# A change to a kernel

A Trainium2 kernel in raw Bass. Each change is traced through the code before it is run; then its result is given, and at the end why.

## The inputs

From the reference program:

~~~python
D_MODEL = 1024
BATCH = 1
SEQ = 512
DEPTH = 1
CHUNK = 64
D_MLSTM = D_MODEL // 2
D_POOL = D_MODEL - D_MLSTM
N_HEADS = 4
HEAD_DIM = D_MLSTM // N_HEADS
CONV_WIDTH = 4
POOL_WINDOWS = (2, 4, 8, 16)
N_POOL_GROUPS = len(POOL_WINDOWS)
POOL_GROUP_DIM = D_POOL // N_POOL_GROUPS
N_EXPERT_GROUPS = 4
EXPERTS_PER_GROUP = 8
N_EXPERTS = N_EXPERT_GROUPS * EXPERTS_PER_GROUP
TOP_K = 2
D_EXPERT = D_MODEL // 2
MOE_BLOCK = 128
EPS = 1e-6
COL_U = 0
COL_V = COL_U + D_MLSTM
COL_O = COL_V + D_MLSTM
COL_I = COL_O + D_MLSTM
COL_F = COL_I + N_HEADS
COL_P = COL_F + N_HEADS
IN_COLS = COL_P + D_POOL
DEPTH_2 = 2
N_A = DEPTH_2 // 2
N_B = DEPTH_2 - N_A
CHUNK_2 = 128
D_GATE = D_MODEL
N_GROUPS = 8
GROUP_DIM = D_GATE // N_GROUPS
N_HEADS_2 = 8
HEAD_DIM_2 = 64
V_DIM = 2 * HEAD_DIM_2
QK_WIDTH = N_HEADS_2 * 2 * HEAD_DIM_2
V_WIDTH = N_HEADS_2 * V_DIM
Q_BLOCK = 128
D_FF = int(math.ceil(8 * D_MODEL / 3 / 256) * 256)
_drawn_inputs = setup_inputs
def setup_inputs(seed=0):
    out = dict(first_inputs(seed))
    for name, value in second_inputs(seed + 1).items():
        if name != "x":
            out[name + "_2"] = value
    return out
def setup_inputs(seed=0):
    import zlib
    import numpy as np
    out = dict(_drawn_inputs(seed))
    spreads = {}
    factors = {'b_igate': 200.0,
     'b_router_group': 3.08,
     'b_router_expert': 2.745,
     'b_norm_2': 3.422,
     'b_lambda_2': 5.873,
     'b_subln_2': 3.441}
    for name, (base, spread) in spreads.items():
        noise = np.random.default_rng([zlib.crc32(name.encode()), seed]).standard_normal(out[name].shape)
        drawn = base * np.exp(spread * noise) if base else spread * noise
        out[name] = jnp.asarray(drawn.astype(out[name].dtype))
    for name, factor in factors.items():
        out[name] = (out[name] * factor).astype(out[name].dtype)
    return out
~~~

## The kernel

This version passes the check below. Parts that the changes do not touch are left out, as marked.

~~~python
from contextlib import ExitStack
import collections
import math
import concourse.bass as bass
from concourse import mybir
F32 = mybir.dt.float32
F32R = mybir.dt.float32r
BF16 = mybir.dt.bfloat16
I32 = mybir.dt.int32
ALU = mybir.AluOpType
ACT = mybir.ActivationFunctionType
AX = mybir.AxisListType.X
P = 128
D = 1024
T = 512
TB = 4
KC = 8
NE = 32
DE = 512
CAP = 128
NOVF = 7
NBLK = NE + NOVF
# ... lines 23 to 39 left out
    def up(self):
        self.n += 1
        return self.sem, 1
    def now(self):
        return self.sem, self.n
class Ring:
    def __init__(self, S, banks):
        self.S, self.banks, self.groups, self.counts = S, banks, {}, {}
# ... lines 48 to 50 left out
    def plan(self, name, n, freed="bank_act", full="mm", on=None, start=0):
        for i in range(start, start + n):
            values = []
            for sem in (full, freed):
                self.counts[sem] = self.counts.get(sem, 0) + 1
                values += [sem, self.counts[sem]]
            turn = self.turn if on is None else on
            z = self.kept[name, i] if (name, i) in self.kept else turn.popleft()
            self.groups[name, i] = values + [z, self.last[z]]
            self.last[z] = (name, i)
            if (name, i) not in self.kept:
                turn.append(z)
    def back(self, name, i=0):
        self.turn.append(self.kept[name, i])
    def bank(self, name, i=0):
        return self.banks[self.groups[name, i][4]]
    def full(self, name, i=0):
        g = self.groups[name, i]
        return self.S(g[0]), g[1]
    def done(self, name, i=0):
        g = self.groups[name, i]
        return self.S(g[2]), g[3]
    def fill(self, name, i=0):
        return self.S(self.groups[name, i][0]), 1
    def free(self, name, i=0):
        return self.S(self.groups[name, i][2]), 1
    def claim(self, e, name, i=0):
        before = self.groups[name, i][5]
        if before is not None:
            e.wait_ge(*self.done(*before))
        return self.bank(name, i)
class Stream:
    def __init__(self, S):
        self.S, self.items, self.w, self.ends, self.index = S, [], [], {}, {}
# ... lines 85 to 99 left out
    def add(self, name, ap, a, b, gain=None):
# ... lines 101 to 131 left out
    def high(self, e, upto):
        while self.n_hi < min(upto, len(self.w)):
# ... lines 134 to 140 left out
            if gain is None:
                for c in (slice(0, n // 2), slice(n // 2, n)):
                    e.activation(hi[:, c], raw[:, c], ACT.Copy).then_inc(self.S("w_hi"), 1)
# ... lines 144 to 150 left out
    def low(self, e, upto):
        while self.n_lo < min(upto, len(self.w)):
# ... lines 153 to 156 left out
            for h, c in enumerate((slice(0, n // 2), slice(n // 2, n))):
                e.wait_ge(self.S("w_hi"), 2 * j + h + 1)
                if gain is None:
                    e.tensor_tensor(lo[:, c], raw[:, c], hi[:, c].bitcast(F32), ALU.subtract).then_inc(self.S("w_lo"), 1)
# ... lines 161 to 176 left out
def program(nc, g, out):
    ctx = ExitStack()
    with ctx:
        scope = [ctx]
        where = {}
        def sb(name, shape, dt=F32):
            t = scope[-1].enter_context(nc.sbuf_tensor(name, shape, dt))
            where[name] = nc.sbuf_base - math.prod(shape[1:]) * (2 if dt == BF16 else 4)
            return t
# ... lines 186 to 191 left out
        S = Sems(nc, ctx)
        R = Ring(S, [ctx.enter_context(nc.psum_tensor(f"ps{i}", [P, 512], F32)) for i in range(8)])
        W = Stream(S)
        def stt(e, o, x, s, y, o1, o2):
            return e.scalar_tensor_tensor(out=o, in0=x, scalar=s, in1=y, op0=o1, op1=o2)
        def mm(e, o, l, r, start, stop):
            return e.matmul(o, l, r, start=start, stop=stop, skip_group_check=True)
# ... lines 199 to 202 left out
        X = sb("X", [P, TB, D])
        XN = sb("XN", [P, TB, D])
# ... lines 205 to 209 left out
        small = sb("small", [P, 64])
# ... lines 211 to 215 left out
        DST = sb("DST", [P, NBLK], I32)
        CT = sb("CT", [1, 8], I32)
        TOK = sb("TOK", [P, NBLK], I32)
# ... lines 219 to 231 left out
        GA, S2 = sb("GA", [P, D]), sb("S2", [P, D])
        EG = sb("EG", [P, 2560])
        G2 = EG[:, 1280:1280 + D]
# ... lines 235 to 237 left out
        hT1 = [sb("hT1h", [P, KC, T], F32R), sb("hT1l", [P, KC, T], F32R)]
        UC = [XN[:, 0, 0:512], XN[:, 0, 512:1024], XN[:, 1, 0:512], XN[:, 1, 512:1024]]
        SO = [XN[:, 2, 0:512], XN[:, 2, 512:1024], XN[:, 3, 0:512], XN[:, 3, 512:1024]]
# ... lines 241 to 250 left out
        QK = [[sb(f"QK{z}{i}", [P, T]) for i in range(2)] for z in range(2)]
# ... lines 252 to 264 left out
        LG = sb("LG", [P, TB, 36])
        CI = sb("CI", [P, 275], I32)
        CJ = sb("CJ", [P, 275])
        ID = sb("ID", [P, 2, 8])
        ST_ = sb("SX", [P, 16, TB])
        W4 = sb("W4", [P, TB, 4])
# ... lines 271 to 274 left out
        AA = sb("AA", [P, TB, 32], BF16)
        ZS = sb("ZS", [P, 2, TB * 32])
        W64 = sb("W64", [P, 2, TB * 32])
        NO = sb("NO", [P, 5, 32])
        SF = sb("SF", [P, 3, 8], I32)
        IDI = sb("IDI", [P, 2, 8], I32)
# ... lines 281 to 287 stand in the diff
        pop()
        pop()
        W.raw.append(sb("raw3", [P, SLOT]))
        for i in range(2, 4):
            W.hi.append(sb(f"whi{i}", [P, SLOT], F32R))
# ... lines 293 to 308 left out
        UT = sb("UT", [P, KC, T])
        hT2 = [sb("hT2h", [P, KC, T], F32R), sb("hT2l", [P, KC, T], F32R)]
# ... lines 311 to 314 left out
        Y2 = [[XN[:, 2 * tb + k, :] for k in range(2)] for tb in range(2)]
# ... lines 316 to 319 left out
        hT3 = [sb("hT3h", [P, KC, T], F32R), sb("hT3l", [P, KC, T], F32R)]
        AT = [sb("ATh", [P, 8, T], F32R), sb("ATl", [P, 8, T], F32R)]
        pop()
        push()
        QO = sb("QO", [P, 8, T])
        KF = sb("KF", [P, 8, T])
        hT4 = [sb("hT4h", [P, KC, T], F32R), sb("hT4l", [P, KC, T], F32R)]
        O2 = sb("O2", [P, T])
# ... lines 328 to 330 left out
        hT5 = [sb("hT5h", [P, KC, T], F32R), sb("hT5l", [P, KC, T], F32R)]
        AT5 = [sb("AT5h", [P, 8, T], F32R), sb("AT5l", [P, 8, T], F32R)]
# ... lines 333 to 414 left out
        A_, V_ = "bank_act", "bank_vec"
# ... lines 416 to 435 left out
        R.plan("tf0", 1, V_, on=six, start=6)
        R.plan("tf0", 1, V_, on=seven, start=7)
# ... lines 438 to 459 left out
        R.plan("ada3", 2, XA, "mm_x", misc)
# ... lines 461 to 466 left out
        R.plan("ada4", 2, XV, "mm_x", sums)
        R.turn.remove(2)
        R.turn.remove(3)
        R.plan("wo0", TB, V_, on=four)
        W.ends[W.index["wo"][1]] = R.full("wo0", 3)
        for name in ("wo1.0", "rb", "wo1.1", "tx0", "wo1.2", "tx1", "lg0", "lg1", "wo1.3", "tx2", "tx3", "lg2", "lg3"):
            if name[:2] == "tx":
                R.plan(f"{name}.0", 1, A_)
                R.plan(f"{name}.1", 1, V_)
            else:
                R.plan(name, 1, V_)
        for i in range(2):
# ... lines 479 to 484 stand in the diff
        for n in range(NE):
            if n > 0:
                R.plan(f"et{n - 1}", 1, V_)
            R.plan(f"eg{n}", 1, A_)
            W.mid(W.index[f"eg{n}"][0])
# ... lines 490 to 494 left out
            if n + 1 < NE:
                R.plan(f"x{n + 1}", 2, V_)
            R.plan(f"eu{n}", 1, V_)
            W.mid(W.index[f"eu{n}"][0])
            W.ends[W.index[f"eu{n}"][1]] = R.full(f"eu{n}")
        R.plan(f"et{NE - 1}", 1, V_)
# ... lines 501 to 503 left out
        R.plan("jn", 2 * TB, V_)
        R.plan("tf1", 8, V_)
# ... lines 506 to 509 left out
        for name, gi in GORDER:
            R.plan(f"{name}.{gi // 2}.{gi % 2}", 1, A_ if name == "gu" else V_)
        for i in range(4):
            W.ends[W.index["gu"][i]] = R.full(f"gu.{i}.1")
        for h in range(2):
            n_plan(f"go{h}", "go", W.index["go"][2 * h:2 * h + 2], V_)
        def ffn_plan(l):
            R.plan(f"tf{2 if l == 0 else 4}", 8, V_)
            ng = nd = 0
            for f0, fn in FG:
                for f in range(0, fn, 2):
                    R.plan(f"fg{l}.{ng}", 2, A_)
                    W.ends[W.index[f"fg{l}"][ng]] = R.full(f"fg{l}.{ng}", 1)
                    R.plan(f"fu{l}.{ng}", 2, V_)
                    W.ends[W.index[f"fu{l}"][ng]] = R.full(f"fu{l}.{ng}", 1)
                    ng += 1
                for h in range(2):
                    js = W.index[f"fd{l}"][nd:nd + 2]
                    if nd < 10:
                        n_plan(f"fd{l}.{f0}.{h}", "fd", js, V_)
# ... lines 530 to 576 left out
        R.turn = collections.deque(sorted(R.turn, key=lambda z: (z == late, z in turned or z in sums)))
# ... lines 578 to 594 left out
        def rms_act(e, c, tb):
            e.activation(XN[:, tb, :], X[:, tb, :], ACT.Square, scale=D ** -0.5, accum_out=small[:, tb:tb + 1]).then_inc(
# ... lines 597 to 605 left out
        def normalize_vec(e, c, *tbs):
            for tb in tbs or range(TB):
                e.wait_ge(S("rstd"), 4 * c + tb + 1)
                e.tensor_scalar(XN[:, tb, :], X[:, tb, :], small[:, 8 + tb:9 + tb], None, ALU.mult).then_inc(S("xn"), 1)
        norm_of = [0, None, 4, 5, 6]
        def features_pe(e, c, lo=0, hi=KC):
            for kc in range(lo, hi):
                b = R.claim(e, f"tf{c}", kc)
                for tb in range(TB):
                    if kc == 0:
                        e.wait_ge(S("xn"), 4 * norm_of[c] + tb + 1)
# ... lines 617 to 623 left out
        def late_features_pe(e, c):
# ... lines 625 to 632 left out
            def rows(tb):
                return S("xn"), SECOND[tb] if c == 1 else 4 * norm_of[c] + tb + 1
            for tb in range(3):
                e.wait_ge(*rows(tb))
# ... lines 637 to 649 left out
        def features_act(e, c, hT, gain):
            for kc in range(KC):
                e.wait_ge(*R.full(f"tf{c}", kc))
                scale = 1.0 if gain is None else gain(kc)
# ... lines 654 to 811 left out
        def ada5_pe(e, *halves):
            for i in halves:
                c, h = i // 2, i % 2
                if h == 0:
                    e.wait_ge(S(f"early{c}"), 32)
                if c == 0:
                    R.claim(e, "ada5", h)
                m = mm(e, R.bank("ada5", h)[:, :], sc[:, c:c + 1].broadcast_to([P, P]), PART5[c][:, h * 512:(h + 1) * 512], c == 0, c == 7)
                if c == 7:
                    m.then_inc(*R.fill("ada5", h))
# ... lines 822 to 875 left out
        def pool_pe(e, gi):
            b = R.claim(e, "pw", gi)
            e.wait_ge(S("pool_in"), gi + 1)
            mm(e, b[:, :], WQ[:, 2, gi, :], CY[gi % 2], True, True).then_inc(*R.fill("pw", gi))
# ... lines 880 to 898 left out
        def first_pe(e):
# ... lines 900 to 911 left out
            e.wait_ge(S("c_pool"), 1)
# ... lines 913 to 942 left out
            e.wait_ge(S("c_pool"), 3)
# ... lines 944 to 977 left out
            def columns(j, k):
# ... lines 979 to 981 left out
                for c in (2 * k, 2 * k + 1):
                    at = c if j == 4 else 8 + c
                    i = mm(e, b[:, at:at + 1], acc[j % 2][:, c * P:(c + 1) * P], onesf[:, 0:1], True, True)
# ... lines 985 to 992 left out
            def bias(kc):
                i = mm(e, rb[:, 0:36], onesf[:, :], WSH[:, kc, :], kc == 0, kc == KC - 1)
# ... lines 995 to 997 left out
            turn_x1_pe(e, 0)
            rows_wo_pe(e, 2)
            turn_x1_pe(e, 1)
            rows_wo_pe(e, 3, lambda kc: logits_pe(e, kc // 4, (2 * kc % 8, 2 * kc % 8 + 1)))
            turn_x1_pe(e, 2)
# ... lines 1003 to 1011 stand in the diff
            for tb in range(TB):
                for s in range(tb + 1):
                    mm(e, b[:, tb * 32:(tb + 1) * 32], tri[:, :] if s == tb else oneb[:, :], AA[:, s, :], s == 0, s == tb)
# ... lines 1015 to 1029 stand in the diff
            for q, j in enumerate(W.index["wo"][2:4]):
                w = W.parts(j)
                for k in range(4):
                    kc = 4 * (1 - q) + k
                    if tb == 0 and k % 2 == 0:
                        e.wait_ge(*W.half(j, k // 2))
# ... lines 1036 to 1040 left out
        def turn_x1_pe(e, tb):
            e.wait_ge(S("x1"), 4 + tb + 1)
            for half in range(2):
                b = R.claim(e, f"tx{tb}.{half}")
                for k in range(4):
                    kc = 4 * half + k
                    i = e.transpose(b[:, k * P:(k + 1) * P], X[:, tb, kc * P:(kc + 1) * P], ident[:, :])
                i.then_inc(*R.fill(f"tx{tb}.{half}"))
        def logits_pe(e, tb, kcs=range(KC)):
# ... lines 1050 to 1053 left out
            for kc in kcs:
                if kc % 4 == 0:
                    e.wait_ge(*R.done(f"tx{tb}.{kc // 4}"))
                i = mm(e, R.bank(f"lg{tb}")[:, 0:36], XF[tb % 2][:, kc, :], WG[:, kc, :], kc == 0, kc == KC - 1)
            if kcs[-1] == KC - 1:
                i.then_inc(*R.fill(f"lg{tb}"))
        def first_act(e, own):
            e.dma_start(CR[:, :], g["c"].rearrange("a (r p) -> (a r) p", p=P)).then_inc(S("cr"), 16)
            for tb in range(TB):
                e.dma_start(X[:, tb, :], g["x"][0, tb * P:(tb + 1) * P, :]).then_inc(S(f"x_in{tb}"), 16)
            e.wait_ge(S("c_vec"), 2)
            e.activation(small[:, 60:61], epst[:, 0:1], ACT.Silu).then_inc(*own.up())
# ... lines 1066 to 1078 left out
            for j in range(2):
                e.activation(WIh[0][:, :, 32 * j:32 * j + 4], WIF[:, :, 4 * j:4 * j + 4], ACT.Copy).then_inc(S("wif_hi"), 1)
# ... lines 1081 to 1092 left out
            def query(h):
# ... lines 1094 to 1096 left out
                e.activation(QK[h % 2][0][:, :], R.bank(f"mq{h}")[:, :], ACT.Copy, scale=float(P) ** -0.5).then_inc(*R.free(f"mq{h}"))
# ... lines 1098 to 1108 left out
            def skip(h):
                e.wait_ge(*R.full(f"mk{h}"))
                e.activation(UC[h], UC[h], ACT.Copy, scale=col("sk", h)).then_inc(S("uc_skip"), 1)
# ... lines 1112 to 1124 left out
            e.activation(RW[2], RW[2], ACT.Exp, scale=-1.0).then_inc(*own.up())
# ... lines 1126 to 1135 left out
            e.activation(E2[:, :, :], RMC[:, 16:32].rearrange("p (a c) -> p a c", a=TB), ACT.Exp, scale=2.0).then_inc(S("e2"), 1)
# ... lines 1137 to 1139 left out
            e.dma_start(y_d.rearrange("(p a) (b n) -> p (a b) n", p=P, n=256),
                        ZR[:, :].unsqueeze(1).broadcast_to([P, 32, 256])).then_inc(S("y_zero"), 16)
# ... lines 1142 to 1167 left out
            for tb in range(TB):
                e.wait_ge(*R.full("v", tb))
                e.activation(VN[:, tb, :, 0:P], R.bank("v", tb)[:, :].rearrange("p (a c) -> p a c", a=4), ACT.Copy).then_inc(
                    *R.free("v", tb))
            for gi in range(4):
                e.wait_ge(*R.done("pw", gi))
                e.activation(hT1[0][:, 4 + gi, :], PT[:, gi, 16:528], ACT.Copy).then_inc(S("mix_hi"), 1)
            W.high(e, W.index["wo"][1] + 1)
            def squares(h):
                for i in range(2):
                    e.wait_ge(*R.full(f"su{h}", i))
                    for k in range(2):
                        tb = 2 * i + k
                        e.activation(QK[h // 2][h % 2][:, tb * P:(tb + 1) * P], R.bank(f"su{h}", i)[:, k * (P + 1):k * (P + 1) + P],
                                     ACT.Square, scale=P ** -0.5, accum_out=HS[:, h, 0, tb:tb + 1]).then_inc(S("h_sq"), 1)
            def mix_high(h):
                e.wait_ge(S("hh"), h + 1)
                e.activation(hT1[0][:, h, :], UC[h], ACT.Copy).then_inc(S("mix_hi"), 1)
            squares(0)
            squares(1)
            e.dma_start(G2, g["norm2_g"].partition_broadcast(P).rearrange("p a d -> p (a d)")).then_inc(S("g2"), 16)
# ... lines 1189 to 1196 left out
            e.activation(small[:, 60:61], epst[:, 0:1], ACT.Exp).then_inc(*own.up())
            def turned(tb):
# ... lines 1199 to 1201 left out
                e.activation(XF[tb % 2][:, 0:4, :], R.bank(f"tx{tb}.0")[:, :].rearrange("p (c n) -> p c n", c=4),
                             ACT.Copy).then_inc(*R.free(f"tx{tb}.0"))
# ... lines 1204 to 1206 left out
            mean_square(0)
            turned(0)
            mean_square(1)
            turned(1)
            mean_square(2)
# ... lines 1212 to 1221 stand in the diff
            e.memset(epst[:, 0:1], EPS).then_inc(S("c_vec"), 1)
            e.memset(epst[:, 1:2], -0.5).then_inc(S("c_vec"), 1)
            e.memset(oneb[:, :], 1.0).then_inc(S("c_vec"), 1)
            for a in AR:
                e.memset(a[:, :].bitcast(F32), 0.0).then_inc(S("c_vec"), 1)
# ... lines 1227 to 1237 left out
            stt(e, modc[:, 8:16], R.bank("ada1")[:, 0:8], 1.0, VT[:, vec["n1"]:vec["n1"] + 8], ALU.add, ALU.mult).then_inc(
# ... lines 1239 to 1245 left out
            for j in range(2):
                s = slice(32 * j, 32 * j + 4)
                e.wait_ge(S("wif_hi"), j + 1)
                e.tensor_tensor(WIh[1][:, :, s], WIF[:, :, 4 * j:4 * j + 4], WIh[0][:, :, s].bitcast(F32),
                                ALU.subtract).then_inc(S("wif_lo"), 1)
            def conv(cb):
# ... lines 1252 to 1256 left out
                for t in range(3):
                    e.wait_ge(*own.now())
                    i = stt(e, cy[:, 3 - t:512], UC[cb][:, 0:509 + t], col("cw", 4 * t + cb), cy[:, 3 - t:512], ALU.mult, ALU.add)
# ... lines 1260 to 1268 left out
            def masked(h):
                e.wait_ge(*R.full(f"mM{h}"))
                if h == 0:
                    e.wait_ge(S("c_pool"), 2)
                else:
                    e.wait_ge(S("ee"), h)
                e.tensor_tensor(tmpT[0][:, :].rearrange("p (a c) -> p a c", a=4),
                                R.bank(f"mM{h}")[:, :].rearrange("p (a c) -> p a c", a=4),
                                neg[:, :].unsqueeze(1).broadcast_to([P, 4, P]), ALU.add).then_inc(S("dg"), 1)
# ... lines 1278 to 1283 left out
            def pooled(gi):
# ... lines 1285 to 1294 left out
                e.tensor_tensor(pw, pw, PT[:, gi, 16:528], ALU.subtract).then_inc(S("pool_in"), 1)
# ... lines 1296 to 1312 left out
            e.wait_ge(S("c_pool"), 5)
# ... lines 1314 to 1318 left out
            stt(e, RW[1], RW[1], 0.0, RW[2], ALU.min, ALU.subtract).then_inc(*own.up())
# ... lines 1320 to 1324 left out
            e.tensor_tensor(RW[0], RW[0], RW[3], ALU.subtract).then_inc(S("gate_r"), 1)
# ... lines 1326 to 1328 left out
            stt(e, RW[3], RW[3], -1.0, RW[2], ALU.mult, ALU.subtract).then_inc(S("gate_m"), 1)
# ... lines 1330 to 1370 left out
            def mix_low(c, x, k):
                e.wait_ge(S("mix_hi"), k)
                e.tensor_tensor(hT1[1][:, c, :], x, hT1[0][:, c, :].bitcast(F32), ALU.subtract).then_inc(S("mix_lo"), 1)
            def scaled(h):
                ms, dd, x, rs = (HS[:, h, k, :] for k in range(4))
                for i in range(2):
                    den = R.bank(f"su{h}", i)[:, 0:258].rearrange("p (a c) -> p a c", a=2)[:, :, P:P + 1]
                    e.wait_ge(S("h_sq"), 4 * h + 2 * i + 2)
                    e.tensor_copy(x[:, 2 * i:2 * i + 2].unsqueeze(2), den).then_inc(*own.up())
# ... lines 1380 to 1386 left out
                stt(e, x, dd, EPS, ms, ALU.mult, ALU.add).then_inc(S("h_var"), 1)
# ... lines 1388 to 1390 left out
                for i in range(2):
                    num = R.bank(f"su{h}", i)[:, 0:258].rearrange("p (a c) -> p a c", a=2)[:, :, 0:P]
                    e.tensor_tensor(tmpT[h % 2][:, 2 * P * i:2 * P * (i + 1)].rearrange("p (a c) -> p a c", a=2), num,
                                    rs[:, 2 * i:2 * i + 2].unsqueeze(2).broadcast_to([P, 2, P]), ALU.mult).then_inc(*R.free(f"su{h}", i))
            def finish(h):
                e.wait_ge(*R.full(f"bk{h}"))
                e.wait_ge(S("uc_skip"), h + 1)
                stt(e, UC[h], R.bank(f"bk{h}")[:, :], col("mn", h), UC[h], ALU.mult, ALU.add).then_inc(*R.free(f"bk{h}"))
# ... lines 1399 to 1417 left out
            def joined(name, i, n, hs):
# ... lines 1419 to 1424 left out
                e.tensor_tensor(X[:, n % 4, hs], X[:, n % 4, hs], t, ALU.add).then_inc(S("x1"), 1)
# ... lines 1426 to 1431 left out
            def rows(tb):
                e.wait_ge(S("rstd"), 4 + tb + 1)
                stt(e, XN[:, tb, :], X[:, tb, :], small[:, 8 + tb:9 + tb], G2[:, :], ALU.mult, ALU.mult).then_inc(*own.up())
                e.wait_ge(*own.now())
                e.tensor_tensor(XN[:, tb, :], XN[:, tb, :], S2[:, :], ALU.add).then_inc(S("xn"), 1)
            def logit(tb):
# ... lines 1438 to 1440 left out
                stt(e, LG[:, tb, :], R.bank(f"lg{tb}")[:, 0:36], small[:, 8 + tb:9 + tb], RB[:, :], ALU.mult, ALU.add).then_inc(
# ... lines 1442 to 1447 left out
            stt(e, GC[:, 0:8], b[:, 0:8], 1.0, VT[:, vec["n2"]:vec["n2"] + 8], ALU.add, ALU.mult).then_inc(*own.up())
# ... lines 1449 to 1454 left out
            for i, w in ((1, WSH), (0, WG)):
                e.tensor_tensor(w[:, :, :], WR[:, :, :], GC[:, 8 * i:8 * i + 8].unsqueeze(2).broadcast_to([P, KC, 36]), ALU.mult).then_inc(
# ... lines 1457 to 1459 left out
            for k in range(2):
                ks = slice(k * 512, (k + 1) * 512)
                e.wait_ge(*R.full("ada4", k))
                e.wait_ge(S("g2"), 16)
                stt(e, G2[:, ks], R.bank("ada4", k)[:, :], 1.0, G2[:, ks], ALU.add, ALU.mult).then_inc(*R.free("ada4", k))
            e.wait_ge(S("c_pool"), 12)
            e.tensor_copy(CJ[:, :], CI[:, :]).then_inc(*own.up())
            e.tensor_scalar(IDI[:, 1, :], CI[:, 267:275], 31, None, ALU.bitwise_and).then_inc(*own.up())
            e.tensor_scalar(IDI[:, 0, :], CI[:, 267:275], 2047 - 31, None, ALU.bitwise_and).then_inc(*own.up())
            e.wait_ge(*own.now())
            e.tensor_copy(ID[:, :, :], IDI[:, :, :]).then_inc(*own.up())
# ... lines 1471 to 1475 left out
            rows(0)
            joined("wo1.2", 0, 6, hs)
            turned(1)
            rows(1)
            logit(0)
            logit(1)
            rows(2)
            joined("wo1.3", 0, 7, hs)
# ... lines 1484 to 1490 stand in the diff
            def bc(x, n):
                return x.unsqueeze(2).broadcast_to([P, TB, n])
            def bt(x, n):
                return x.unsqueeze(1).broadcast_to([P, TB, n])
            def sx(i):
                return ST_[:, i, :]
            EJ, EB = CJ[:, 36:68], CJ[:, 68:100]
            gl = LG[:, :, 0:4]
            e.memset(NO[:, 4, :], 0.0).then_inc(*own.up())
            e.wait_ge(*R.done("lg3"))
            e.tensor_reduce(sx(0), gl, AX, ALU.max).then_inc(*own.up())
            e.wait_ge(*own.now())
            e.tensor_tensor(W4[:, :, :], gl, bc(sx(0), 4), ALU.is_equal).then_inc(*own.up())
            e.wait_ge(*own.now())
            e.tensor_tensor(W4[:, :, :], W4[:, :, :], bt(CJ[:, 0:4], 4), ALU.mult).then_inc(*own.up())
            e.wait_ge(*own.now())
            e.tensor_reduce(sx(1), W4[:, :, :], AX, ALU.max).then_inc(*own.up())
            e.wait_ge(*own.now())
            e.tensor_tensor(OG[:, :, :], W4[:, :, :], bc(sx(1), 4), ALU.not_equal).then_inc(*own.up())
            e.wait_ge(*own.now())
            for tb in range(TB):
                stt(e, LE[:, tb, :].rearrange("p (a c) -> p a c", a=4), OG[:, tb, :].unsqueeze(2).broadcast_to([P, 4, 8]), -BIG,
                    LG[:, tb, 4:36].rearrange("p (a c) -> p a c", a=4), ALU.mult, ALU.add).then_inc(*own.up())
            e.wait_ge(*own.now())
            for k in range(2):
                e.tensor_reduce(sx(4 + k), LE[:, :, :], AX, ALU.max).then_inc(*own.up())
                e.wait_ge(*own.now())
                e.tensor_tensor(W32[:, :, :], LE[:, :, :], bc(sx(4 + k), 32), ALU.is_equal).then_inc(*own.up())
                e.wait_ge(*own.now())
                e.tensor_tensor(W32[:, :, :], W32[:, :, :], bt(CJ[:, 4:36], 32), ALU.mult).then_inc(*own.up())
                e.wait_ge(*own.now())
                e.tensor_reduce(sx(6), W32[:, :, :], AX, ALU.max).then_inc(*own.up())
                e.wait_ge(*own.now())
                e.tensor_tensor(OH[:, k, :, :], W32[:, :, :], bc(sx(6), 32), ALU.is_equal).then_inc(*own.up())
                e.wait_ge(*own.now())
                if k == 0:
# ... lines 1527 to 1535 stand in the diff
            e.wait_ge(*R.full("rk"))
            CN = R.bank("rk")[:, 128:160]
# ... lines 1538 to 1544 stand in the diff
            e.wait_ge(*own.now())
            e.tensor_tensor_scan(NO[:, 1, :], NO[:, 0, :], NO[:, 4, :], 0.0, ALU.add, ALU.add).then_inc(*own.up())
            e.wait_ge(*own.now())
            e.tensor_tensor(NO[:, 2, :], NO[:, 1, :], NO[:, 0, :], ALU.subtract).then_inc(*own.up())
            e.wait_ge(*own.now())
            e.tensor_scalar(NO[:, 3, :], NO[:, 2, :], float(CAP), float((NE - 1) * CAP), ALU.mult, ALU.add).then_inc(*own.up())
            e.wait_ge(*own.now())
            e.tensor_tensor(NO[:, 3, :], NO[:, 3, :], EB, ALU.subtract).then_inc(*own.up())
            e.wait_ge(*own.now())
            stt(e, ZZ[1], RKp, float(CAP), bt(NO[:, 3, :], 32), ALU.is_ge, ALU.mult).then_inc(*R.free("rk"))
# ... lines 1555 to 1557 left out
            e.tensor_tensor(W64[:, :, :], OH[:, :, :, :].rearrange("p k t n -> p k (t n)"),
                            ZS[:, 0, :].unsqueeze(1).broadcast_to([P, 2, TB * 32]), ALU.mult).then_inc(*own.up())
            e.wait_ge(*own.now())
            SLT, SROW, SBLK = (SF[:, i, :] for i in range(3))
            e.tensor_reduce(SLT, W64[:, :, :].rearrange("p k (t n) -> p (k t) n", t=TB), AX, ALU.max).then_inc(*own.up())
            e.wait_ge(*own.now())
# ... lines 1564 to 1581 stand in the diff
            e.wait_ge(*own.now())
# ... lines 1583 to 1599 stand in the diff
            e.tensor_tensor(IE[:, :, :], NO[0:1, 1, :].unsqueeze(1).broadcast_to([1, NOVF, 32]), n_of, ALU.is_gt).then_inc(*own.up())
            e.tensor_tensor(IF_[:, :, :], NO[0:1, 2, :].unsqueeze(1).broadcast_to([1, NOVF, 32]), n_of, ALU.is_le).then_inc(*own.up())
            e.tensor_scalar(CV[:, 7:8], NO[0:1, 1, 31:32], -1.0, float(NOVF), ALU.mult, ALU.add).then_inc(*own.up())
            e.wait_ge(*own.now())
            e.tensor_tensor(IE[:, :, :], IE[:, :, :], IF_[:, :, :], ALU.mult).then_inc(*own.up())
            e.wait_ge(*own.now())
            e.tensor_tensor(IE[:, :, :], IE[:, :, :], EJ[0:1, :].unsqueeze(1).broadcast_to([1, NOVF, 32]), ALU.mult).then_inc(*own.up())
# ... lines 1607 to 1610 left out
        def first_pool(e, own):
            e.memset(ident[:, :], 0.0).then_inc(*own.up())
            e.wait_ge(*own.now())
            e.affine_select(out=ident[:, :], in_=ident[:, :], compare_op=ALU.not_equal, fill=1.0, base=0,
                            pattern=[[-1, P]], channel_multiplier=1).then_inc(S("c_pool"), 1)
# ... lines 1616 to 1619 left out
            e.affine_select(out=neg[:, :], in_=neg[:, :], compare_op=ALU.is_ge, fill=-BIG, base=0,
                            pattern=[[1, P]], channel_multiplier=-1).then_inc(S("c_pool"), 1)
# ... lines 1622 to 1624 left out
            e.affine_select(out=sv, in_=sv, compare_op=ALU.not_equal, fill=1.0, base=0,
                            pattern=[[1, 4], [0, P]], channel_multiplier=-1).then_inc(S("c_pool"), 1)
# ... lines 1627 to 1629 left out
            e.affine_select(out=tri[:, :], in_=tri[:, :], compare_op=ALU.is_gt, fill=0.0, base=0,
                            pattern=[[1, P]], channel_multiplier=-1).then_inc(S("c_pool"), 1)
            e.iota(RI[:, :], pattern=[[1, 16]], base=1, channel_multiplier=0).then_inc(S("c_pool"), 1)
# ... lines 1633 to 1659 left out
            for h in range(4):
                e.wait_ge(S("h_var"), h + 1)
                e.tensor_tensor(HS[:, h, 3, :], HS[:, h, 2, :], epst[:, 1:2].broadcast_to([P, TB]), ALU.pow).then_inc(S("h_root"), 1)
            e.wait_ge(S("hh"), 4)
            e.iota(CI[:, 0:4], pattern=[[-1, 4]], base=4, channel_multiplier=0).then_inc(S("c_pool"), 1)
            e.iota(CI[:, 4:36], pattern=[[-1, 32]], base=32, channel_multiplier=0).then_inc(S("c_pool"), 1)
            e.iota(CI[:, 36:68], pattern=[[1, 32]], base=0, channel_multiplier=0).then_inc(S("c_pool"), 1)
# ... lines 1667 to 1673 stand in the diff
            rms_pool(e, own, 1, 0, 1)
            rows_out(0)
            rms_pool(e, own, 1, 2)
# ... lines 1677 to 1683 stand in the diff
            e.indirect_dma_start(out=XN[:, n % 4, :], out_offset=None, in_=xn_d,
                                 in_offset=bass.IndirectOffsetOnAxis(ap=TOK[:, n:n + 1], axis=0),
                                 bounds_check=T - 1, oob_is_err=False).then_inc(S(f"rows{n % 4}"), 16)
        def spread(e, n):
            z = n % 2
            e.wait_ge(*R.done(f"ey{n}", 1))
# ... lines 1690 to 1702 stand in the diff
                if n < NE - 1:
                    spread(e, n)
                if n == 8:
                    gates_pool(e)
                if n == 12:
# ... lines 1708 to 1715 left out
        def gates_pool(e):
            for k in range(2):
                for tb in range(TB):
                    e.tensor_scalar(DG[:, k, tb, :], ident[:, :], small[:, 32 + 4 * k + tb:33 + 4 * k + tb], None, ALU.mult).then_inc(
                        S("weights"), 1)
        def gating_pool(e):
            for q in range(2):
                e.wait_ge(S(f"wsn{q}"), 16)
                e.affine_select(out=WSN[q], in_=WSN[q], compare_op=ALU.is_ge, fill=0.0, base=0,
                                pattern=[[0, 4], [-1, P]], channel_multiplier=1).then_inc(S("ws_masked"), 1)
        def last_rows_pool(e, own):
            e.wait_ge(S("gates_out"), 16)
            e.wait_ge(S("gates"), 2)
            e.indirect_dma_start(out=LASTG[:, 0:1], out_offset=None, in_=gate_d,
                                 in_offset=bass.IndirectOffsetOnAxis(ap=LASTI[:, 2:3], axis=0),
                                 bounds_check=2 * T - 1, oob_is_err=False).then_inc(S("gates_in"), 16)
            e.iota(HOTI[:, :], pattern=[[1, T]], base=0, channel_multiplier=0).then_inc(*own.up())
            e.tensor_copy(LASTG[:, 1:2], TOK[:, NE - 1:NE]).then_inc(*own.up())
# ... lines 1734 to 1737 left out
            e.tensor_scalar(HOT[:, :], HOT[:, :], LASTG[:, 1:2], LASTG[:, 0:1], ALU.is_equal, ALU.mult).then_inc(S("weights"), 1)
        def last_rows_vec(e, own):
            d, row, block = DST[:, NE - 1:NE], LASTI[:, 0:1], LASTI[:, 1:2]
            e.tensor_scalar(row, d, P - 1, None, ALU.bitwise_and).then_inc(*own.up())
            e.wait_ge(*own.now())
            e.tensor_tensor(block, d, row, ALU.subtract).then_inc(*own.up())
# ... lines 1744 to 1757 left out
        def gating_act(e):
            for q in range(2):
                e.wait_ge(*R.full("ws", q))
                e.activation(WS[:, 4 * q:4 * q + 4, :], R.bank("ws", q)[:, :].rearrange("p (c n) -> p c n", c=4),
                             ACT.Copy).then_inc(*R.free("ws", q))
        def turn_pe(e, n):
            e.wait_ge(S(f"rows{n % 4}"), 16 * (n // 4 + 1))
# ... lines 1765 to 1829 left out
        def turn_act(e, n):
            if n >= 2:
                e.wait_ge(*R.full(f"eu{n - 2}"))
            for half in range(2):
                e.wait_ge(*R.full(f"x{n}", half))
                e.activation(XT[n % 2][0][:, 4 * half:4 * half + 4, :],
                             R.bank(f"x{n}", half)[:, :].rearrange("p (c n) -> p c n", c=4), ACT.Copy).then_inc(S("xt_hi"), 1)
        def turn_vec(e, n):
            for half in range(2):
                hi, lo = (XT[n % 2][i][:, 4 * half:4 * half + 4, :] for i in (0, 1))
                e.wait_ge(S("xt_hi"), 2 * n + half + 1)
                e.tensor_tensor(lo, R.bank(f"x{n}", half)[:, :].rearrange("p (c n) -> p c n", c=4), hi.bitcast(F32),
                                ALU.subtract).then_inc(*R.free(f"x{n}", half))
        def out_act(e, own, n):
# ... lines 1844 to 1846 left out
            for hh in range(2):
                e.wait_ge(*R.full(f"ey{n}", hh))
                e.activation(YB[z][:, hh * 512:(hh + 1) * 512], R.bank(f"ey{n}", hh)[:, :], ACT.Copy).then_inc(*R.free(f"ey{n}", hh))
        def experts_act(e, own):
            turn_act(e, 0)
            def gated(n):
# ... lines 1853 to 1855 left out
                e.activation(GTs[0][:, :, :], R.bank(f"et{n}")[:, :].rearrange("p (c n) -> p c n", c=4),
                             ACT.Copy).then_inc(S("gt_hi"), 1)
# ... lines 1858 to 2026 left out
        def join_vec(e, own):
            def second(tb):
                e.wait_ge(S("rstd"), 8 + 2 * tb + 1)
                e.tensor_scalar(XN[:, tb, :], XN[:, tb, :], small[:, 8 + tb:9 + tb], None, ALU.mult).then_inc(S("xn"), 1)
# ... lines 2031 to 2042 left out
                e.tensor_tensor(XN[:, tb, :], X[:, tb, :], FGa[:, :], ALU.mult).then_inc(S("xn"), 1)
# ... lines 2044 to 2062 left out
        def join_pool(e, own):
            for tb in range(TB):
                m1, m2, both, w, first = (small[:, k + tb:k + tb + 1] for k in (0, 4, 8, 16, 20))
# ... lines 2066 to 2071 left out
                e.tensor_tensor(both, w, epst[:, 1:2], ALU.pow).then_inc(S("rstd"), 1)
# ... lines 2073 to 2262 left out
        def attn_pool(e, own):
# ... lines 2264 to 2266 left out
            e.affine_select(out=AB, in_=AB, compare_op=ALU.is_ge, fill=BIG, base=384, pattern=[[-1, T]],
                            channel_multiplier=1).then_inc(S("slope"), 1)
# ... lines 2269 to 2632 left out
        def attn_vec(e, own):
# ... lines 2634 to 2658 left out
            def scale(h):
# ... lines 2660 to 2845 left out
~~~

## The check

Each version is built for the chip and then run in the instruction-level simulator with its race detector on. The run must end, and the outputs must be finite and agree with the reference within bounds. A version can fail by a data race, a semaphore race, a deadlock, NaN or inf, wrong values, a read of memory that it has not written, or a refusal by the build. The simulator fills memory that was never written with NaN and refuses most reads of bytes that still belong to an earlier tile.

## Change 1, to the kernel above

~~~diff
--- before.py
+++ after.py
@@ -281,7 +281,6 @@
         RH = sb("RH", [P, 8, P], BF16)
         OB = sb("OB", [P, 8, NBLK])
         OI = [sb(f"OI{i}", [P, 8, NBLK], BF16) for i in range(2)]
-        TV = sb("TV", [P, 3, NBLK])
         IE = sb("IE", [1, NOVF, 32])
         IF_ = sb("IF", [1, NOVF, 32])
         CV = sb("CV", [1, 8])
@@ -479,6 +478,7 @@
             W.ends[W.index["wo"][2 + i]] = R.full("wo1.3")
         R.plan("rk", 1, V_)
         R.plan("tok", 1, V_)
+        R.plan("tok2", 1, V_)
         R.plan("ada5", 2, XV, "mm_x", collections.deque((2, 3)))
         R.turn.extend((2, 3))
         R.plan("x0", 2, V_)
@@ -1003,9 +1003,8 @@
             ada5_pe(e, 0, 1)
             turn_x1_pe(e, 3)
             logits_pe(e, 2)
-            ada5_pe(e, 2)
             logits_pe(e, 3)
-            ada5_pe(e, 3, 4, 5)
+            ada5_pe(e, 2, 3, 4, 5, 6, 7, 8)
             b = R.claim(e, "rk")
             e.wait_ge(S("chosen"), 1)
             e.wait_ge(S("c_pool"), 4)
@@ -1015,15 +1014,16 @@
             for s in range(TB):
                 i = mm(e, b[:, 128:160], oneb[:, :], AA[:, s, :], s == 0, s == 3)
             i.then_inc(*R.fill("rk"))
-            ada5_pe(e, 6, 7, 8, 9, 10, 11)
-            b = R.claim(e, "tok")
-            for i in range(8):
-                e.wait_ge(S("slot_row"), 1 + i // 4)
-                for k in range(2):
-                    if i == 0:
-                        e.wait_ge(S("slot_id"), k + 1)
-                    m = mm(e, b[:, 0:NBLK], RH[:, i, :], OI[k][:, i, :], i + k == 0, i + k == 8)
-            m.then_inc(*R.fill("tok"))
+            ada5_pe(e, 9, 10, 11)
+            for name, first in (("tok", 0), ("tok2", 4)):
+                b = R.claim(e, name)
+                for i in range(first, 8):
+                    e.wait_ge(S("slot_row"), 1 + i // 4)
+                    for k in range(2):
+                        if first + i == 0:
+                            e.wait_ge(S("slot_id2") if k else S("slot_id"), 1)
+                        m = mm(e, b[:, 0:NBLK], RH[:, i, :], OI[k][:, i, :], i + k == first, i + k == 8)
+                m.then_inc(*R.fill(name))
             ada5_pe(e, 12, 13, 14, 15)
         def rows_wo_pe(e, tb, between=None):
             b = R.claim(e, f"wo1.{tb}")
@@ -1212,10 +1212,12 @@
             turned(2)
             mean_square(3)
             turned(3)
-            e.wait_ge(S("g_shift"), 1)
-            e.activation(W4[:, :, :], W4[:, :, :], ACT.Exp).then_inc(S("g_exp"), 1)
-            e.wait_ge(S("e_shift"), 1)
-            e.activation(ST_[:, 7, :], ST_[:, 7, :], ACT.Exp).then_inc(S("e_exp"), 1)
+            e.wait_ge(S("rstd"), 8)
+            e.activation(XN[:, 3, :], X[:, 3, :], ACT.Copy, scale=small[:, 11:12]).then_inc(S("row3"), 1)
+            e.wait_ge(S("max_off"), 1)
+            e.activation(W4[:, :, :], W4[:, :, :], ACT.Exp).then_inc(S("gate_exp"), 1)
+            e.wait_ge(S("max_off"), 2)
+            e.activation(ST_[:, 7, :], ST_[:, 7, :], ACT.Exp).then_inc(S("gate_exp"), 1)
             W.high(e, W.index["eg0"][1] + 1)
         def first_vec(e, own):
             e.memset(onesf[:, :], 1.0).then_inc(S("c_vec"), 1)
@@ -1484,7 +1486,7 @@
             turned(2)
             turned(3)
             logit(2)
-            rows(3)
+            e.wait_ge(S("rstd"), 8)
             logit(3)
             route_vec(e, own)
         def route_vec(e, own):
@@ -1527,9 +1529,9 @@
                     stt(e, LE[:, :, :], OH[:, 0, :, :], -2.0 * BIG, LE[:, :, :], ALU.mult, ALU.add).then_inc(*own.up())
                     e.wait_ge(*own.now())
             e.tensor_tensor(AA[:, :, :], OH[:, 0, :, :], OH[:, 1, :, :], ALU.add).then_inc(S("chosen"), 1)
-            e.tensor_tensor(W4[:, :, :], gl, bc(sx(0), 4), ALU.subtract).then_inc(S("g_shift"), 1)
-            e.tensor_tensor(sx(7), sx(5), sx(4), ALU.subtract).then_inc(S("e_shift"), 1)
-            e.wait_ge(S("g_exp"), 1)
+            e.tensor_tensor(W4[:, :, :], gl, bc(sx(0), 4), ALU.subtract).then_inc(S("max_off"), 1)
+            e.tensor_tensor(sx(7), sx(5), sx(4), ALU.subtract).then_inc(S("max_off"), 1)
+            e.wait_ge(S("gate_exp"), 1)
             e.tensor_reduce(sx(2), W4[:, :, :], AX, ALU.add).then_inc(*own.up())
             e.wait_ge(*own.now())
             e.reciprocal(sx(3), sx(2)).then_inc(*own.up())
@@ -1538,7 +1540,7 @@
             RKp = R.bank("rk")[:, 0:128].rearrange("p (t n) -> p t n", t=TB)
             ZZ = [ZS[:, i, :].rearrange("p (t n) -> p t n", t=TB) for i in range(2)]
             e.tensor_scalar(NO[:, 0, :], CN, float(CAP), None, ALU.is_gt).then_inc(*own.up())
-            e.tensor_tensor(ZZ[0], RKp, bt(EB, 32), ALU.add).then_inc(S("ranked"), 1)
+            e.tensor_tensor(ZZ[0], RKp, bt(EB, 32), ALU.add).then_inc(*own.up())
             for m in (2.0, 3.0):
                 e.wait_ge(*own.now())
                 stt(e, NO[:, 0, :], CN, m * CAP, NO[:, 0, :], ALU.is_gt, ALU.add).then_inc(*own.up())
@@ -1564,18 +1566,22 @@
             e.tensor_scalar(SROW, SLT, CAP - 1, None, ALU.bitwise_and).then_inc(*own.up())
             e.wait_ge(*own.now())
             e.tensor_tensor(SBLK, SLT, SROW, ALU.subtract).then_inc(*own.up())
-            for k in range(2):
-                e.tensor_tensor(RH[:, 4 * k:4 * k + 4, :], bt(CI[:, 100:228], P), bc(SROW[:, 4 * k:4 * k + 4], P),
-                                ALU.is_equal).then_inc(S("slot_row"), 1)
-                if k == 0:
-                    e.wait_ge(*own.now())
-                    e.tensor_tensor(OB[:, :, :], CI[:, 228:267].unsqueeze(1).broadcast_to([P, 8, NBLK]),
-                                    SBLK.unsqueeze(2).broadcast_to([P, 8, NBLK]), ALU.is_equal).then_inc(*own.up())
-                    e.wait_ge(*own.now())
-                    for i in range(2):
-                        e.tensor_tensor(OI[i][:, :, :], OB[:, :, :], ID[:, i, :].unsqueeze(2).broadcast_to([P, 8, NBLK]),
-                                        ALU.mult).then_inc(S("slot_id"), 1)
-            e.wait_ge(S("e_exp"), 1)
+            e.tensor_tensor(RH[:, 0:4, :], bt(CI[:, 100:228], P), bc(SROW[:, 0:4], P), ALU.is_equal).then_inc(S("slot_row"), 1)
+            e.wait_ge(*own.now())
+            e.tensor_tensor(OB[:, :, :], CI[:, 228:267].unsqueeze(1).broadcast_to([P, 8, NBLK]),
+                            SBLK.unsqueeze(2).broadcast_to([P, 8, NBLK]), ALU.is_equal).then_inc(S("slots"), 1)
+            e.wait_ge(S("slots"), 1)
+            e.tensor_tensor(OI[0][:, :, :], OB[:, :, :], ID[:, 0, :].unsqueeze(2).broadcast_to([P, 8, NBLK]), ALU.mult).then_inc(
+                S("slot_id"), 1)
+            e.tensor_tensor(RH[:, 4:8, :], bt(CI[:, 100:228], P), bc(SROW[:, 4:8], P), ALU.is_equal).then_inc(S("slot_row"), 1)
+            e.wait_ge(*R.full("tok"))
+            e.tensor_scalar(TOK[:, :], R.bank("tok")[:, 0:NBLK], -1.0, 2.0 * T, ALU.mult, ALU.add).then_inc(*R.free("tok"))
+            second = CI[:, 228:267]
+            e.wait_ge(*R.full("tok2"))
+            e.tensor_scalar(second, R.bank("tok2")[:, 0:NBLK], 0.0, float(T), ALU.is_gt, ALU.mult).then_inc(*R.free("tok2"))
+            e.wait_ge(*R.done("tok2"))
+            e.tensor_tensor(DST[:, :], TOK[:, :], second, ALU.add).then_inc(S("tokens"), 1)
+            e.wait_ge(S("gate_exp"), 2)
             e.tensor_scalar(sx(8), sx(7), 1.0, None, ALU.add).then_inc(*own.up())
             e.wait_ge(*own.now())
             e.reciprocal(sx(8), sx(8)).then_inc(*own.up())
@@ -1583,17 +1589,6 @@
             e.tensor_tensor(small[:, 32:36], sx(8), sx(3), ALU.mult).then_inc(*own.up())
             e.wait_ge(*own.now())
             e.tensor_tensor(small[:, 36:40], small[:, 32:36], sx(7), ALU.mult).then_inc(S("gates"), 1)
-            v = R.bank("tok")[:, 0:NBLK]
-            none, dest, tok = (TV[:, i, :] for i in range(3))
-            e.wait_ge(*R.full("tok"))
-            e.tensor_scalar(none, v, 0.0, 8.0 * T, ALU.is_equal, ALU.mult).then_inc(*own.up())
-            e.wait_ge(*own.now())
-            stt(e, dest, v, -1.0, none, ALU.add, ALU.add).then_inc(*R.free("tok"))
-            e.wait_ge(*R.done("tok"))
-            e.tensor_scalar(tok, dest, float(T), float(-T), ALU.is_ge, ALU.mult).then_inc(*own.up())
-            e.wait_ge(*own.now())
-            e.tensor_tensor(TOK[:, :], tok, dest, ALU.add).then_inc(S("tokens"), 1)
-            e.tensor_copy(DST[:, :], dest).then_inc(S("tokens"), 1)
         def table_vec(e, own):
             EJ = CJ[:, 36:68]
             n_of = CJ[0:1, 36:36 + NOVF].unsqueeze(2).broadcast_to([1, NOVF, 32])
@@ -1667,7 +1662,7 @@
             e.iota(CI[:, 68:100], pattern=[[CAP, 32]], base=0, channel_multiplier=0).then_inc(S("c_pool"), 1)
             e.iota(CI[:, 100:228], pattern=[[1, P]], base=0, channel_multiplier=0).then_inc(S("c_pool"), 1)
             e.iota(CI[:, 228:267], pattern=[[CAP, NBLK]], base=0, channel_multiplier=0).then_inc(S("c_pool"), 1)
-            e.iota(CI[:, 267:275], pattern=[[T, 2], [P, 4]], base=1, channel_multiplier=1).then_inc(S("c_pool"), 1)
+            e.iota(CI[:, 267:275], pattern=[[0, 2], [-P, 4]], base=2 * T, channel_multiplier=-1).then_inc(S("c_pool"), 1)
             def rows_out(tb):
                 e.wait_ge(S("xn"), 4 + tb + 1)
                 e.dma_start(xn_d[tb * P:(tb + 1) * P, :], XN[:, tb, :]).then_inc(S("xn_out"), 16)
@@ -1677,7 +1672,16 @@
             rows_out(1)
             rms_pool(e, own, 1, 3)
             rows_out(2)
+            e.wait_ge(S("row3"), 1)
+            e.wait_ge(*R.done("ada4", 1))
+            e.tensor_tensor(XN[:, 3, :], XN[:, 3, :], G2[:, :], ALU.mult).then_inc(*own.up())
+            e.wait_ge(*own.now())
+            e.wait_ge(*R.done("ada3", 1))
+            e.tensor_tensor(XN[:, 3, :], XN[:, 3, :], S2[:, :], ALU.add).then_inc(S("xn"), 1)
             rows_out(3)
+            e.wait_ge(S("slots"), 1)
+            e.tensor_tensor(OI[1][:, :, :], OB[:, :, :], ID[:, 1, :].unsqueeze(2).broadcast_to([P, 8, NBLK]), ALU.mult).then_inc(
+                S("slot_id2"), 1)
         def fetch(e, n):
             if n >= 4:
                 e.wait_ge(*R.full(f"x{n - 4}", 1))
@@ -1690,13 +1694,14 @@
             e.indirect_dma_start(out=y_d, out_offset=bass.IndirectOffsetOnAxis(ap=DST[:, n:n + 1], axis=0),
                                  in_=YB[z][:, :], in_offset=None, bounds_check=2 * T - 1, oob_is_err=False).then_inc(S(f"y_out{z}"), 16)
         def experts_pool(e, own):
-            e.wait_ge(S("tokens"), 2)
+            e.wait_ge(*R.done("tok"))
             e.wait_ge(S("xn_out"), 64)
             for n in range(4):
                 fetch(e, n)
             e.wait_ge(S("gates"), 1)
             e.dma_start(gate_d.rearrange("(p i) o -> p (i o)", p=P), small[:, 32:40]).then_inc(S("gates_out"), 16)
             e.wait_ge(S("y_zero"), 16)
+            e.wait_ge(S("tokens"), 1)
             for n in range(NE):
                 if n + 4 < NE:
                     fetch(e, n + 4)
~~~

### Trace

1. Hunks in order.
- `TV` is dropped.
- Plan `tok2` is added (1 bank, freed by `bank_vec`).
- PE moves `ada5_pe` halves 2 and 6 to 8 ahead of `rk`, and runs two token groups instead of one.
- ACT writes XN row block 3 and signals `row3`; `max_off` and `gate_exp` replace `g_shift`, `e_shift`, `g_exp`, `e_exp`.
- Vector drops `rows(3)` for a wait on `rstd`.
- `ranked` becomes `own.up()`.
- Route splits RH, OB, OI and builds TOK and DST before the gates.
- The id iota is rebased.
- Pool finishes XN block 3 and writes `OI[1]`.
- `experts_pool` waits on `R.done("tok")`, then on `tokens` 1.

2. Encoding. `pattern=[[0, 2], [-P, 4]], base=2 * T, channel_multiplier=-1` gives 1024 − 128·tb − p, in column order 4k+tb. First value 1024; tb=1, p=5 gives 891; last 1024−384−127 = 513. The masks 31 and 2016 split it: 1024 keeps bit 10, and 891 = 864+27. Is each part exact in BF16? The high part is a multiple of 32 up to 1024 (at most six significant bits), the low part at most 31, so it is. Each slot gets one contribution, so PSUM holds 1024−token, and `-1.0, 2.0 * T` gives the token. An empty slot gives 1024, beyond `bounds_check=T - 1`. Values agree.

3. Second choice. `tok2` sums i=4..7, which is k=1. `is_gt` 0 times 512 gives 512 or 0, and DST = TOK + second: token, or token+512. An empty slot gives 1024+0, beyond 1023, so the scatter skips it. The old empty value was 4095. Does `last_rows_vec` depend on that? With 1024, row = 0 and block = 1024, so a gate index formed from them may fall in bounds (the lines forming it are left out). The result is `is_equal` of the 0..511 iota with TOK=1024, then multiplied by the gate: 0 for any finite gate. An in-bounds row gathers a written gate, after `gates_out`. What LASTG holds when the row is skipped is unseen, but skipping is the old behaviour. No wrong value follows.

4. Matmul flags. `tok`: start when i+k==0, only (0,0); stop when i+k==8, only (7,1). `tok2`, first=4: start when i+k==4, only (4,0); stop at (7,1). The id wait runs when first+i==0, so in the first group only: k=0 waits `slot_id`, k=1 waits `slot_id2`. In `tok2` all operands are already covered, and `slot_row` reached 2 at i=4 of the first group. The PSUM page says two groups open at once in the same bank and quadrant cannot both start with `first_mm`, since the second's start clears the first's bits; here each has its own plan and claim, and the first closes before the second opens.

5. Ring counts. Plan order is rk, tok, tok2; PE fills in that order; vector frees rk at `ZZ[1]`, then tok, then tok2. `mm` and `bank_vec` counts therefore match. Later groups move one bank along, but `claim` waits on `self.last[z]`, which follows the shift. Banks 2 and 3 are out of the turn until after ada5. Whether unseen plans assume bank positions cannot be seen.

6. XN block 3. ACT waits `rstd` 8 (4+3+1), which Pool raises in `rms_pool(e, own, 1, 3)`. That depends on ACT's own square pass, so the scratch write to XN block 3 is complete. `scale=small[:, 11:12]` is 8+tb for tb=3, and Copy with a column scale already exists in `skip(h)`. Pool waits `row3`, then `R.done("ada4", 1)`: both G2 stores carry `R.free("ada4", k)`, so both halves are in. `ada3` is planned with `XA`; its S2 store is left out, but the name and width agree. Between Pool's two operations stands `own.now()`, which the GPSIMD page demands only across cores. All operands are SBUF.

7. `xn` now has two incrementers. Vector takes it to 5, 6, 7; Pool passes `rows_out(2)` at 7 before its own increment to 8. So 8 is met by one known increment, and `rows_out(3)` waits for it. The next vector increments shown are in `join_vec`; those in `second` stand behind `rstd` values that Pool raises later. Likely closed. The next writer of XN block 3 is `fetch(3)`, after `xn_out` 64.

8. Vector loses `rows(3)` and its wait on `rstd`; `e.wait_ge(S("rstd"), 8)` stands before `logit(3)`, which reads small[:,11].

9. Could Pool, PE and vector wait in a circle? Vector waits tok; PE waits `slot_id2`; Pool waits `slots`, raised by vector before its wait on tok. Pool reaches that after `row3`, from ACT, which needs only `rstd` 8 there. ACT then waits `max_off`, before which vector waits on none of these. The `ada5` halves up to 8 need early3 and early4; the loads are left out, and nothing printed ties them to rk.

10. Pool's `OI[1]`: OB is complete by `slots`; ID was stored earlier and vector waited `own.now()` before OB. Vector writes `OI[0]`, a different tensor. Legal types.

11. `second = CI[:, 228:267]` overwrites ids that OB read. `e.wait_ge(S("slots"), 1)` on vector precedes it, and Pool reads ID, not CI. CJ was copied earlier. RAW into DST: the SBUF write of `second` and TOK are both counted in `bank_vec`, and `R.done("tok2")` waits for them, as the VectorE page requires for a same-engine read after write.

12. Renames. `max_off` 1 is the W4 subtract and 2 the sx(7) subtract, both on vector, whose queue the Trainium skill page on PSUM calls strict FIFO; ACT waits 1 then 2. `gate_exp` 1 and 2 come from ACT, whose second exponent waits for `max_off` 2. The `ranked` write is now `own`, covered by the first `own.now()` of the m loop. An unseen waiter on `ranked` or on `tokens` 2 would hang; none is printed. Five names leave and five arrive (`row3`, `max_off`, `gate_exp`, `slots`, `slot_id2`).

13. Consumers. `fetch` uses TOK after `R.done("tok")`; `spread` uses DST after `tokens` 1. The `gates` wait precedes the gate store, and vector raises gates after tokens without needing the expert loop. G2, S2 and the route buffers have later overlays: ada5's last halves follow `slot_id2`, hence follow Pool's reads of G2 and S2. The guard on `raw3` and `whi2` over the popped region is left out; TV was formerly read after tok, so a guard on tok alone would have been too early already.

14. Weighing: no printed line yields a fault. The riskiest new access is Pool's read of G2 and S2 together with its write to XN block 3, closed by `R.done("ada4", 1)`, `R.done("ada3", 1)` and `row3`. Remaining doubt lies with unseen waits and overlays. The forecast is that the version will pass.

Verdict before the run: it passes the check (chance of passing: 77 in 100).

### Result

The version passed the check. It also gave the right result on a Trainium2 chip.

## Why change 1 passed

A near version failed with a data race:

~~~text
RaceCondition: Single-core race (core 0)
READ(small) without proper synchronization with prior op WRITE(small) which is Pool instruction #68, but this READ is only synchronized with Pool instructions through #65.
Prior Instruction I-17983 :  PL TensorTensor wait:S[pool_self]>=23 out=[dt.float32@small_set+11:[[64, 128], [1, 1]]] in=[dt.float32@small_set+11:[[64, 128], [1, 1]], dt.float32@epst_set+1:[[2, 128], [1, 1]]] op=AluOpType.pow  update:S[rstd]++1
[cut]
~~~

From that version to this one:

~~~diff
--- before.py
+++ after.py
@@ -1487,4 +1487,5 @@
             turned(3)
             logit(2)
+            e.wait_ge(S("rstd"), 8)
             logit(3)
             route_vec(e, own)
~~~

The easiest place to break was `logit(3)`. Its scalar is `small[:, 8 + tb:9 + tb]`, so tb=3 reads `small[:, 11]`. Before the change `rows(3)` ran ahead of it on the vector engine, and its `e.wait_ge(S("rstd"), 4 + tb + 1)`, value 8, covered that read too. The change takes `rows(3)` off the vector engine, and the wait goes with it. In the printed code `e.wait_ge(S("rstd"), 8)` now stands before `logit(3)` in its place.

ACT's wait on `rstd` 8 guards ACT's own accesses; it does not order `logit(3)` on the vector queue.

The near version lacks exactly the vector wait. Its message names Pool TensorTensor I-17983, a `pow` writing `small_set+11` and raising `rstd`, and a READ of `small` synchronized only through Pool #65 where #68 was needed. The part of the message shown does not print the reading instruction; likely it is `logit(3)`, since the one added line stands directly before it.

The deciding rule comes from the code and the message: a consumer on another engine than the producer needs a wait on its own engine that covers the producer's write. The skill's architecture page agrees, saying engines run in parallel and synchronize only through semaphores. The passing run on a chip is consistent with this; no chip run of the near version is shown.

The trace in hindsight. The forecast was right. Step 8 decided it: it saw that the wait leaves with `rows(3)` and that the new one covers small[:,11]. Step 14 nevertheless ranked Pool's XN block 3 work as the riskiest access.

Step 1 is false in "halves 2 and 6 to 8 ahead of `rk`": half 2 already stood ahead of `rk`. It only moved behind `logits_pe(e, 3)`; halves 6, 7 and 8 are the ones newly ahead.

Steps 3, 5, 6, 9, 12 and 13 left points open on left-out lines: the last-row code, bank positions, the S2 store, the early loads, unseen waiters and overlay guards. The result shows that none of these broke this version.

To carry over. When a helper call moves off an engine, list the waits inside it and check each later read on that engine which those waits also covered, here the per-row scalar in `small` that `logit(3)` reads.
